# A change to a kernel

A Trainium2 kernel in Tile. Each change is traced through the code before it is run; then its result is given, and at the end why.

## The inputs

From the reference program:

~~~python
D_MODEL = 1024
BATCH = 1
SEQ = 512
DEPTH = 1
BRANCH_WIDTH = D_MODEL
N_BRANCH = 3
EPS = 1e-6
NEG_INF = -1e30
FORCED = 1e4
LRU_WIDTH = BRANCH_WIDTH
LRU_BLOCKS = 8
LRU_BLOCK = LRU_WIDTH // LRU_BLOCKS
CONV_WIDTH = 4
LRU_C = 8.0
NSA_HEADS = 16
NSA_KV_HEADS = 4
NSA_GROUP = NSA_HEADS // NSA_KV_HEADS
NSA_HEAD_DIM = BRANCH_WIDTH // NSA_HEADS
NSA_WIDTH = NSA_HEADS * NSA_HEAD_DIM
CMP_BLOCK = 32
CMP_STRIDE = 16
CMP_HIDDEN = 256
SLC_BLOCK = 64
SLC_TOP_N = 8
SLC_Q_BLOCK = 64
WINDOW = 256
Q_BLOCK = 128
GLA_HEADS = 4
GLA_KEY_WIDTH = D_MODEL // 2
GLA_VALUE_WIDTH = BRANCH_WIDTH
GLA_DK = GLA_KEY_WIDTH // GLA_HEADS
GLA_DV = GLA_VALUE_WIDTH // GLA_HEADS
GLA_GATE_RANK = 16
GLA_TAU = 16.0
GLA_CHUNK = 32
REL_BUCKETS = 32
REL_MAX_EXACT = 16
REL_MAX_DIST = 128
D_FF = -(-8 * D_MODEL // (3 * 256)) * 256
IN_WIDTH = sum(IN_SIZES)
kernel_name = "hybrid_rglru_nsa_gla_block"
_drawn_inputs = setup_inputs
def setup_inputs(seed: int = 0) -> dict:
    key = jax.random.key(seed)
    ks = jax.random.split(key, 20)
    f32 = jnp.float32
    def nrm(k, shape, scale):
        return jax.random.normal(k, shape, f32) * scale
    u = jax.random.uniform(ks[8], (DEPTH, LRU_WIDTH), f32, 0.9, 0.999)
    s = u ** (1.0 / LRU_C)
    return {
        "x": nrm(ks[0], (BATCH, SEQ, D_MODEL), 1.0),
        "rel_table": nrm(ks[1], (REL_BUCKETS, NSA_HEADS), 0.5),
        "norm_g": 1.0 + nrm(ks[2], (DEPTH, 4, D_MODEL), 0.05),
        "w_in": nrm(ks[3], (DEPTH, D_MODEL, IN_WIDTH), D_MODEL ** -0.5),
        "conv_w": nrm(ks[4], (DEPTH, CONV_WIDTH, LRU_WIDTH), CONV_WIDTH ** -0.5),
        "conv_b": nrm(ks[5], (DEPTH, LRU_WIDTH), 0.01),
        "lru_w_gates": nrm(ks[6], (DEPTH, 2, LRU_BLOCKS, LRU_BLOCK, LRU_BLOCK), LRU_BLOCK ** -0.5),
        "lru_b_gates": nrm(ks[7], (DEPTH, 2, LRU_WIDTH), 0.01),
        "lru_lambda": jnp.log(s) - jnp.log1p(-s),
        "cmp_pos": nrm(ks[9], (DEPTH, 2, CMP_BLOCK, NSA_HEAD_DIM), 0.1),
        "cmp_w1": nrm(ks[10], (DEPTH, 2, CMP_BLOCK * NSA_HEAD_DIM, CMP_HIDDEN), (CMP_BLOCK * NSA_HEAD_DIM) ** -0.5),
        "cmp_w2": nrm(ks[11], (DEPTH, 2, CMP_HIDDEN, NSA_HEAD_DIM), CMP_HIDDEN ** -0.5),
        "gla_wa2": nrm(ks[12], (DEPTH, GLA_GATE_RANK, GLA_KEY_WIDTH), GLA_GATE_RANK ** -0.5),
        "gla_ba": 1.0 + nrm(ks[13], (DEPTH, GLA_KEY_WIDTH), 0.5),
        "gla_norm": 1.0 + nrm(ks[14], (DEPTH, GLA_DV), 0.05),
        "w_branch": nrm(ks[15], (DEPTH, N_BRANCH, BRANCH_WIDTH, D_MODEL), BRANCH_WIDTH ** -0.5),
        "w_out": nrm(ks[16], (DEPTH, D_MODEL, D_MODEL), D_MODEL ** -0.5),
        "w_ffn_in": nrm(ks[17], (DEPTH, D_MODEL, 2 * D_FF), D_MODEL ** -0.5),
        "w_ffn_out": nrm(ks[18], (DEPTH, D_FF, D_MODEL), D_FF ** -0.5),
    }
def setup_inputs(seed=0):
    import zlib
    import numpy as np
    out = dict(_drawn_inputs(seed))
    spreads = {}
    factors = {'lru_b_gates': 31.647}
    for name, (base, spread) in spreads.items():
        noise = np.random.default_rng([zlib.crc32(name.encode()), seed]).standard_normal(out[name].shape)
        drawn = base * np.exp(spread * noise) if base else spread * noise
        out[name] = __import__('jax').numpy.asarray(drawn.astype(out[name].dtype))
    for name, factor in factors.items():
        out[name] = (out[name] * factor).astype(out[name].dtype)
    return out
~~~

## The kernel

This version passes the check below. Parts that the changes do not touch are left out, as marked.

~~~python
import math
from contextlib import ExitStack
import numpy as np
import concourse.bass as bass
import concourse.tile as tile
from concourse import mybir
from concourse._compat import with_exitstack
F32 = mybir.dt.float32
F32R = mybir.dt.float32r
I32 = mybir.dt.int32
AF = mybir.ActivationFunctionType
OP = mybir.AluOpType
AX = mybir.AxisListType
PSUM = bass.MemoryType.PSUM
DRAM = bass.MemoryType.DRAM
S, D, DFF = 512, 1024, 2816
TB = S // 128
# ... lines 18 to 20 left out
G, R, HD = 4, 4, 64
NCMP = 31
CH = 32
GELU_C = math.sqrt(2.0 / math.pi)
LRU_X, LRU_G, NSA_Q, NSA_KV = 0, 1024, 2048, 3072
NSA_GATE, GLA_Q, GLA_K, GLA_V, GLA_OG, GLA_LR, MERGE = 4608, 4656, 5168, 5680, 6704, 7728, 7744
INW = 10816
K_CMP, V_CMP, K_SLC, V_SLC, K_WIN, V_WIN = (NSA_KV + 256 * i for i in range(6))
JMAX = 511
# ... lines 30 to 38 stand in the diff
    n = np.maximum(dist, 0)
    nf = np.maximum(n, 16).astype(np.float32)
    large = 16 + (np.log(nf / np.float32(16)) / np.float32(math.log(8)) * np.float32(16)).astype(np.int32)
    return np.where(n < 16, n, np.minimum(large, 31))
def bias_select():
    d1 = JMAX - np.arange(LINE)
    d2 = WMAX - np.arange(WLINE)
    b1 = np.where(d1 >= 0, rel_bucket(d1), 32)
# ... lines 47 to 50 left out
def hybrid_block_kernel(ctx, tc, x, rel_table, norm_g, w_in, conv_w, conv_b, lru_w_gates, lru_b_gates,
# ... lines 52 to 54 left out
    v_, a_, g_, pe, sy = nc.vector, nc.scalar, nc.gpsimd, nc.tensor, nc.sync
    def dap(t, off, ap):
        return bass.AP(tensor=t.tensor, offset=t.offset + off, ap=[list(p) for p in ap])
    def f(t):
        return t.bitcast(F32)
    consts = ctx.enter_context(tc.tile_pool(name="consts", bufs=1))
    wpool = ctx.enter_context(tc.tile_pool(name="wpool", bufs=3))
    dram = ctx.enter_context(tc.tile_pool(name="dram", bufs=1, space=DRAM))
    state = {"lo": 0}
    def load_raw(aps, tag="wraw"):
        raw = wpool.tile([128, 1024], F32, name="wraw")
        for sel_, ap in aps:
            sy.dma_start(sel_(raw), ap)
        return raw
    def split_w(raw, lo_eng):
        hi = wpool.tile([128, 1024], F32R, name="whi")
        lo = wpool.tile([128, 1024], F32R, name="wlo")
        a_.copy(hi, raw)
        lo_eng.tensor_tensor(lo, raw, f(hi), op=OP.subtract)
        return hi, lo
    lo_engines = {"v": [v_], "g": [g_], "vg": [v_, g_]}
# ... lines 76 to 80 left out
    def piece(w, off, width, segs, kh):
        aps = []
        p = 0
        for c, n in segs:
            aps.append((lambda t, p=p, n=n: t.rearrange("p (k c) -> p k c", k=4)[:, :, p:p + n],
                        dap(w, off + kh * 512 * width + c, [[width, 128], [128 * width, 4], [1, n]])))
            p += n
        hi, lo = split_w(load_raw(aps), lo_eng())
        return hi.rearrange("p (k c) -> p k c", k=4), lo.rearrange("p (k c) -> p k c", k=4)
    def chunk(w, off, width, segs):
        return [piece(w, off, width, segs, kh) for kh in range(2)]
    def mm3(ps, lh, ll, rh, rl, first, last):
        pe.matmul(ps, lh, rh, start=first, stop=False)
# ... lines 94 to 114 stand in the diff
                mm3(ps[tb], ah[:, kk, t], al[:, kk, t], h[:, k], l[:, k],
                    kk == 0 and tb % 2 == 0, kk == 7 and tb % 2 == 1)
                if k % 2:
                    yield
    def gemm_t(ch, act, pools=None):
        ps = psum_t(pools)
        for kh in range(2):
            (h, l), (ah, al) = ch[kh], act
            for part_ in (h, l):
                for n in range(2):
                    c = slice(n * 128, n * 128 + 128)
                    for k in range(4):
                        kk = kh * 4 + k
                        pe.matmul(ps[n], part_[:, k, c], ah[:, kk], start=kk == 0 and part_ is h,
                                  stop=kk == 7 and part_ is l)
                        if part_ is h:
                            pe.matmul(ps[n], h[:, k, c], al[:, kk], start=False, stop=False)
        return ps
    def gemm_tok(ch, act):
        ps = psum_tok()
        for kh in range(2):
            for _ in steps_tok(ps, ch[kh], kh, act):
                pass
        return ps
    ident = consts.tile([128, 128], F32)
    ii = consts.tile([128, 64], F32)
    blkmask = consts.tile([128, 4], F32)
# ... lines 142 to 145 left out
    g_.memset(ident, 1.0)
    g_.affine_select(ident, ident, pattern=[[1, 128]], compare_op=OP.is_equal, fill=0.0, base=0, channel_multiplier=-1)
    v_.memset(cst[:, 0:1], EPS)
    v_.memset(cst[:, 1:2], 1.0)
    hp = ctx.enter_context(tc.tile_pool(name="hp", bufs=1))
    hh = hp.tile([128, 8, S], F32R, name="hh")
    hl = hp.tile([128, 8, S], F32R, name="hl")
    hT = (hh, hl)
    def rstd_of(ss, n, pool):
        w = ss.shape[1]
# ... lines 156 to 158 left out
        v_.tensor_scalar(m, ss, 1.0 / n, EPS, op0=OP.mult, op1=OP.add)
# ... lines 160 to 166 left out
        v_.tensor_scalar(t, t, -0.5, 1.5, op0=OP.mult, op1=OP.add)
        v_.tensor_tensor(r, r, t, op=OP.mult)
        return r
    def transpose_split(src, tb, dst, pool, tag):
        dh, dl = dst
        for q4 in range(2):
            ps = pool.tile([128, 4, 128], F32, name="tps", tag=tag)
            for j in range(4):
                ft = q4 * 4 + j
                pe.transpose(ps[:, j], src[:, ft * 128:(ft + 1) * 128], ident)
            o_h = dh[:, q4 * 4:q4 * 4 + 4, tb * 128:(tb + 1) * 128]
            o_l = dl[:, q4 * 4:q4 * 4 + 4, tb * 128:(tb + 1) * 128]
# ... lines 179 to 188 stand in the diff
    mo = tc.tile_pool(name="mo", bufs=1, side="right")
    mo_pool = mo.__enter__()
    line_d = dram.tile([16, LINE + WLINE], F32, name="line_d")
    with tc.tile_pool(name="pre", bufs=1) as pp:
        xts = [pp.tile([128, D], F32, name=f"xt{tb}") for tb in range(TB)]
        for tb in range(TB):
            sy.dma_start(xts[tb], x[0, tb * 128:(tb + 1) * 128, :])
        g8 = pp.tile([8, 128], F32, name="g8")
        a_.dma_start(g8, dap(norm_g, 0, [[128, 8], [1, 128]]))
        wz = pp.tile([128, 128], F32, name="wz")
        v_.memset(wz, 0.0)
        a_.activation(cst[:, 2:3], cst[:, 0:1], AF.Sqrt)
        gp8 = po.tile([128, 128], F32, name="gp8", tag="o")
        for i in range(WARM):
            pe.matmul(gp8, wz, wz, start=True, stop=True)
# ... lines 204 to 210 stand in the diff
            a_.activation(jk, xt, AF.Square, accum_out=ss)
            rs = rstd_of(ss, D, pp)
            v_.tensor_scalar(xt, xt, rs[:, 0:1], None, op0=OP.mult)
            for ft in range(8):
                pe.transpose(tps[ft][:, tb * 128:(tb + 1) * 128], xt[:, ft * 128:(ft + 1) * 128], ident)
        for ft in range(8):
            a_.activation(hh[:, ft], tps[ft], AF.Copy, scale=g0[:, ft:ft + 1])
            v_.scalar_tensor_tensor(hl[:, ft], tps[ft], g0[:, ft:ft + 1], f(hh[:, ft]), op0=OP.mult, op1=OP.subtract)
    def small_consts(pp):
        v_.tensor_tensor(ii, ident[:, 0:64], ident[:, 64:128], op=OP.add)
        b32 = pp.tile([128, 4], F32, name="b32")
        b32b = pp.tile([128, 4], F32, name="b32b")
        g_.iota(b32, pattern=[[-32, 4]], base=0, channel_multiplier=1, allow_small_or_imprecise_dtypes=True)
        v_.tensor_scalar(b32b, b32, 0.0, None, op0=OP.is_ge)
        v_.tensor_scalar(b32, b32, 32.0, None, op0=OP.is_lt)
        v_.tensor_tensor(blkmask, b32, b32b, op=OP.mult)
        pi = pp.tile([128, 1], F32, name="pi")
# ... lines 228 to 237 stand in the diff
        sy.dma_start(pr[32:40], dap(conv_b, 0, [[128, 8], [1, 128]]))
        sy.dma_start(pr[40:48], dap(lru_lambda, 0, [[128, 8], [1, 128]]))
        sy.dma_start(pr[48:64], dap(lru_b_gates, 0, [[128, 16], [1, 128]]))
        sy.dma_start(pr[64:68], dap(gla_ba, 0, [[128, 4], [1, 128]]))
        tb33 = pp.tile([33, 16], F32, name="tb33")
        v_.memset(tb33, NEG)
        sy.dma_start(tb33[0:32], rel_table)
        selt = []
        for c0, n in ((0, LINE), (LINE, WLINE)):
            t = pp.tile([33, n], F32, name="selt", tag="bias", bufs=NBIAS)
            sy.dma_start(t, sel[:, c0:c0 + n])
            selt.append(t)
        return ws, pr, tb33, selt
    def small_params(pp, ws, pr, tb33, selt):
        pps = pt.tile([128, 128], F32, name="pps", tag="pt")
        pe.transpose(pps, pr, ident)
        v_.tensor_copy(par, pps)
        for (c0, n), t in zip(((0, LINE), (LINE, WLINE)), selt):
            line = pp.tile([16, n], F32, name="line", tag="bias", bufs=NBIAS)
            for c in range(0, n, 512):
                m = min(512, n - c)
                lps = pt.tile([128, 512], F32, name="lps", tag="pt")
                pe.matmul(lps[:16, :m], tb33, t[:, c:c + m], start=True, stop=True)
                v_.tensor_copy(line[:, c:c + m], lps[:16, :m])
            sy.dma_start(line_d[:, c0:c0 + n], line)
    def small_proj(pp, ws):
        w2 = pp.tile([128, 8, 128], F32R, name="ws2", tag="p1", bufs=NP1)
        v_.tensor_copy(w2[:, :, 0:64], ws)
        v_.tensor_tensor(w2[:, :, 64:128], ws, f(w2[:, :, 0:64]), op=OP.subtract)
        sps = pa.tile([128, S], F32, name="sps", tag="a")
        for k in range(8):
            pe.matmul(sps, w2[:, k], hh[:, k], start=k == 0, stop=False)
            pe.matmul(sps, w2[:, k], hl[:, k], start=False, stop=k == 7)
        lr = pp.tile([16, S], F32, name="lr", tag="t_o", bufs=2)
        a_.copy(lr, sps[64:80])
        v_.tensor_tensor(lr, lr, sps[0:16], op=OP.add)
        v_.memset(f(smallT), 0.0)
        v_.tensor_copy(smallT[0:16], lr)
# ... lines 276 to 282 stand in the diff
        a_.activation(gates, gps[:, :, 16:64], AF.Sigmoid)
    actx = ExitStack()
    yb = yf.tile([128, 2, R, S], F32, name="yf")
    M = mo_pool.tile([128, 8, S], F32, name="M")
    w1s = [M.rearrange("p k (j c) -> p (k j) c", j=2), yb.rearrange("p g r (j c) -> p (g r j) c", j=2)]
    def load_w1(kind):
        for j8 in range(2):
            sy.dma_start(w1s[kind][:, j8 * 8:j8 * 8 + 8],
# ... lines 291 to 300 stand in the diff
            for gi in range(2):
                for u in range(2):
                    (a_.copy if u else v_.tensor_copy)(x2[u * 64:u * 64 + 64, 2 * gp + gi],
                                                       pv[gi * 64:gi * 64 + 64, :, u])
    def cmp_blocks(kind, x2):
        pos = par[:, 68 + 16 * kind:84 + 16 * kind]
        xp = []
        for jh in range(2):
            t = ap_.tile([128, 8, G, 32], F32, name="xp", tag="p1", bufs=NP1)
            v_.memset(t[:, :, :, 31:32], 0.0)
            for g in range(G):
                src = x2[:, g].rearrange("p (c j) -> p c j", j=8)
                v_.tensor_tensor(t[:, :, g, 0:31].rearrange("p j c -> p c j"), src[:, jh:jh + 31],
                                 pos[:, None, jh * 8:jh * 8 + 8].to_broadcast([128, 31, 8]), op=OP.add)
            xp.append(t)
        return xp
    def cmp_hid(kind, xp, hid, part):
        w1 = w1s[kind]
        for j4 in part:
            for hb in range(2):
                for jj in range(4):
                    j = j4 * 4 + jj
                    pe.matmul(hid[hb], w1[:, j, hb * 128:hb * 128 + 128],
                              xp[j // 8][:, j % 8].rearrange("p g c -> p (g c)"), start=j == 0, stop=j == 15)
# ... lines 325 to 331 stand in the diff
            a_.activation(sq, sq, AF.Tanh, scale=GELU_C)
            v_.scalar_tensor_tensor(ge[:, hb], sq, 1.0, hid[hb], op0=OP.add, op1=OP.mult)
        return ge
    def cmp_out(kind, ge):
        w2t = ap_.tile([128, 2, 128], F32, name="w2t")
        for d2 in range(2):
            sy.dma_start(w2t[:, :, d2 * 64:d2 * 64 + 64],
                         dap(cmp_w2, kind * 256 * 64, [[64, 128], [128 * 64, 2], [1, 64]]))
        if kind == 0:
            ps = pa.tile([128, 128], F32, name="kcps", tag="a")
            for hb in range(2):
# ... lines 343 to 374 stand in the diff
        def load():
            if len(pcs) < len(todo):
                jb, kh = todo[len(pcs)]
# ... lines 378 to 440 stand in the diff
            sl2, oc, ow = slice(S, S + 32 + nw), 0, 32
        else:
# ... lines 443 to 615 stand in the diff
    mp = mctx.enter_context(tc.tile_pool(name="mp", bufs=1))
    def split_y(src):
        yh = yp.tile([128, 8, S], F32R, name="yh")
        yl = yp.tile([128, 8, S], F32R, name="yl")
        for k in range(8):
            a_.copy(yh[:, k], src[:, k])
            v_.tensor_tensor(yl[:, k], src[:, k], f(yh[:, k]), op=OP.subtract)
        return yh, yl
    def branch_chunk(i, col):
        if i != 1:
            return chunk(w_branch, i * D * D, D, [(col, 256)])
        res = []
        for gp in range(2):
            aps = []
            for gi in range(2):
                aps.append((lambda t, gi=gi: t[gi * 64:gi * 64 + 64].rearrange("p (k c) -> p k c", k=4),
                            dap(w_branch, D * D + (gp * 512 + gi * 256) * D + col,
                                [[D, 64], [64 * D, 4], [1, 256]])))
            hi, lo = split_w(load_raw(aps), lo_eng())
            res.append((hi.rearrange("p (k c) -> p k c", k=4), lo.rearrange("p (k c) -> p k c", k=4)))
        return res
    def merge(i, Y, last=None, cs=range(4)):
        for c in cs:
            if i == 1:
                sgs = [M[:, 2 * c], M[:, 2 * c + 1]]
                for sg in sgs:
                    a_.activation(sg, sg, AF.Sigmoid)
            else:
                gch = chunk(w_in, 0, INW, [(MERGE + i * D + c * 256, 256)])
                sgs = [mp.tile([128, S], F32, name="sg", bufs=2) for _ in range(2)]
                for sg, ps in zip(sgs, gemm_t(gch, hT)):
                    a_.activation(sg, ps, AF.Sigmoid)
            for j, ps in enumerate(gemm_t(branch_chunk(i, c * 256), Y)):
                k = 2 * c + j
                v_.tensor_tensor(sgs[j], sgs[j], ps, op=OP.mult)
                if i == 1:
                    continue
                (v_ if last else g_).tensor_tensor(M[:, k], M[:, k], sgs[j], op=OP.add)
                if last:
                    a_.copy(last[0][:, k], M[:, k])
                    v_.tensor_tensor(last[1][:, k], M[:, k], f(last[0][:, k]), op=OP.subtract)
    lctx = ExitStack()
    lp = lctx.enter_context(tc.tile_pool(name="lru", bufs=1))
    ya = mp.tile([128, 8, S], F32, name="ya")
    wa = mp.tile([128, 512], F32R, name="wa", tag="sg", bufs=2)
    wr = mp.tile([16, 512], F32, name="wr", tag="sg", bufs=2)
    sy.dma_start(wr, gla_wa2[0])
    v_.memset(f(wa), 0.0)
    for r in (0, 64):
        a_.copy(wa[r:r + 16], wr)
    v_.tensor_tensor(wa[32:48], wr, f(wa[0:16]), op=OP.subtract)
    def log1p_small(e, pool, w):
# ... lines 668 to 670 left out
        v_.tensor_scalar(u, e, 1.0, None, op0=OP.add)
        a_.activation(l, u, AF.Ln)
        v_.tensor_scalar(u, u, -1.0, None, op0=OP.add)
        v_.tensor_scalar(m, u, 0.0, None, op0=OP.is_equal)
        v_.tensor_tensor(u, u, m, op=OP.add)
        v_.reciprocal(u, u)
        v_.tensor_tensor(u, u, l, op=OP.mult)
        v_.tensor_tensor(u, u, m, op=OP.max)
        v_.tensor_tensor(u, u, e, op=OP.mult)
# ... lines 680 to 685 left out
    v_.tensor_tensor(e8, sn8, lam, op=OP.min)
    a_.activation(e8, e8, AF.Exp)
    l8 = log1p_small(e8, lp, 8)
    v_.scalar_tensor_tensor(sp8, sn8, 0.0, l8, op0=OP.max, op1=OP.add)
    v_.tensor_scalar(sn8, sp8, -8.0, None, op0=OP.mult)
    v_.tensor_scalar(sp8, sp8, 8.0, None, op0=OP.mult)
    def lru_x(cp):
        xch_ = chunk(w_in, 0, INW, [(LRU_X + cp * 256, 256)])
        cts = (2 * cp, 2 * cp + 1)
# ... lines 695 to 697 left out
        for j, ps in enumerate(gemm_t(xch_, hT)):
# ... lines 699 to 702 left out
            v_.tensor_scalar(xc[:, j], xa[:, 3:], w(3), par[:, 32 + cts[j]:33 + cts[j]], op0=OP.mult, op1=OP.add)
# ... lines 704 to 711 left out
        for kk in range(2):
# ... lines 713 to 717 left out
        v_.tensor_tensor(gwl, raw, f(gwh), op=OP.subtract)
        ga = lp.tile([128, 2, S], F32, name="ga", bufs=2)
        for j, ps in enumerate(gemm_t(gch_, hT)):
# ... lines 721 to 733 left out
        g_.tensor_tensor(g2, ga, ga, op=OP.mult)
        v_.tensor_scalar(g2, g2, 0.044715, 1.0, op0=OP.mult, op1=OP.add)
        g_.tensor_tensor(g2, g2, ga, op=OP.mult)
        for j, ct in enumerate(cts):
            a_.activation(th[:, j], rr[:, j], AF.Tanh, scale=sp8[:, ct:ct + 1])
        a_.activation(g2, g2, AF.Tanh, scale=GELU_C)
        for j, ct in enumerate(cts):
            a_.activation(rr[:, j], rr[:, j], AF.Exp, scale=sn8[:, ct:ct + 1])
        g_.tensor_tensor(ii_, ii_, xc, op=OP.mult)
        a2 = lp.tile([128, 2, S], F32, name="a2")
        v_.tensor_tensor(a2, rr, rr, op=OP.mult)
        v_.scalar_tensor_tensor(a2, a2, 1.0, th, op0=OP.add, op1=OP.mult)
        a_.activation(a2, a2, AF.Sqrt)
        v_.tensor_tensor(ii_, ii_, a2, op=OP.mult)
        v_.scalar_tensor_tensor(ga, g2, 1.0, ga, op0=OP.add, op1=OP.mult)
# ... lines 749 to 752 left out
    for cp in range(4):
# ... lines 754 to 763 left out
    gp_ = gctx.enter_context(tc.tile_pool(name="gla", bufs=1))
# ... lines 765 to 783 left out
        ps = pa.tile([128, S], F32, name="zps", tag="a") if h < 2 else pt.tile([128, S], F32, name="zps", tag="pt")
# ... lines 785 to 788 left out
        a_.activation(e, ps, AF.Abs, bias=ba)
        v_.tensor_scalar(m, ps, ba, 0.0, op0=OP.add, op1=OP.min)
        zs.append((e, m))
    for e, m in zs:
        a_.activation(e, e, AF.Exp, scale=-1.0)
    for e, m in zs:
        a_.activation(e, e, AF.Ln, bias=cst[:, 1:2])
    for h, (e, m) in enumerate(zs):
        g_.tensor_tensor(e, m, e, op=OP.subtract)
        v_.tensor_tensor_scan(BB[h], cmask, e, 0.0, op0=OP.mult, op1=OP.add)
    merge(1, Yb, cs=ZC)
    def gla_head(h, Yc):
# ... lines 801 to 807 left out
        a_.activation(eb, B, AF.Exp, scale=1 / 16)
        a_.activation(en, B, AF.Exp, scale=-1 / 16)
        g_.tensor_tensor(ee.rearrange("p (n c) -> p n c", c=CH), Bc[:, :, 31:32].to_broadcast([128, 16, CH]), Bc,
                         op=OP.subtract)
        a_.activation(ee, ee, AF.Exp, scale=1 / 16)
        d = eb.rearrange("p (b n c) -> p b n c", b=4, c=CH)[:, :, :, 31]
        QT = gp_.tile([128, 4, 7, CH], F32, name="qt")
        QS = gp_.tile([128, 4, 4, CH], F32, name="qs")
# ... lines 816 to 820 left out
        v_.tensor_tensor(KT, psk, en, op=OP.mult)
        v_.tensor_tensor(KE, psk, ee, op=OP.mult)
# ... lines 823 to 835 left out
        ps = pa.tile([128, 4, 128], F32, name="atps", tag="a")
# ... lines 837 to 853 left out
        for tb, ps in enumerate(gemm_tok(vch, hT)):
            a_.copy(V[:, tb], ps)
        tps = pt.tile([128, 3, 128], F32, name="kst", tag="pt")
# ... lines 857 to 860 left out
        ST = gp_.tile([128, 3, 256], F32, name="st")
# ... lines 862 to 881 left out
        for tb, ps in enumerate(gemm_tok(och, hT)):
            sg = gp_.tile([128, 256], F32, name="gsg", bufs=2)
# ... lines 884 to 912 left out
    def wo_piece(i):
        hf, c, kh = i // 4, i // 2 % 2, i % 2
# ... lines 915 to 924 left out
    def wo_use(ps, i, tb):
        t = slice(tb * 128, tb * 128 + 128)
        c, kh = i // 2 % 2, i % 2
# ... lines 928 to 934 left out
        for hf, ps in enumerate(pss):
# ... lines 936 to 948 left out
    def wo_psum():
        return [pg.tile([128, 512], F32, name="gps", tag="g") for _ in range(2)]
    h2 = [hp.tile([128, 8, S], F32R, name=n) for n in ("hh", "hl")]
    wo = []
    pss = [wo_psum(), wo_psum()]
    for i in range(8):
        wo.append(wo_piece(i))
        for tb in range(2):
            wo_use(pss[tb][i // 4], i, tb)
    mixes = [out_norm(tb, pss[tb]) for tb in range(2)]
    for tb in (2, 3):
        ps = wo_psum()
# ... lines 961 to 967 left out
    c0, c1 = ffn_chunk(0), ffn_chunk(1)
    pss = [[pg.tile([128, S], F32, name="gps", tag="g") for _ in range(2)] for _ in range(2)]
# ... lines 970 to 988 left out
    fp = ctx.enter_context(tc.tile_pool(name="ffn", bufs=1))
    NF = DFF // 128
    ah = fp.tile([128, NF, S], F32R, name="ah")
    al = fp.tile([128, NF, S], F32R, name="al")
    def ffn_act(j, ps, pu):
        sg = fp.tile([128, S], F32, name="fsg", bufs=2)
        a_.activation(sg, ps, AF.Silu)
        v_.tensor_tensor(sg, sg, pu, op=OP.mult)
# ... lines 997 to 1003 left out
    with tc.tile_pool(name="facc", bufs=1, space=PSUM) as fa, tc.tile_pool(name="fin", bufs=1) as fi:
# ... lines 1005 to 1021 left out
        for hf in range(2):
# ... lines 1023 to 1030 left out
        for tb in range(TB):
# ... lines 1032 to 1044 left out
_INS = ['x', 'rel_table', 'norm_g', 'w_in', 'conv_w', 'conv_b', 'lru_w_gates', 'lru_b_gates', 'lru_lambda', 'cmp_pos', 'cmp_w1', 'cmp_w2', 'gla_wa2', 'gla_ba', 'gla_norm', 'w_branch', 'w_out', 'w_ffn_in', 'w_ffn_out']
_OUTS = [((1, 512, 1024), 'float32')]
def kernel(**inputs):
# ... lines 1048 to 1053 left out
    feed = [(name, inputs[name]) for name in _INS] + [("sel", bias_select())]
    for name, a in feed:
        a = np.ascontiguousarray(a)
        arrays[f"in_{name}_dram"] = a
        args.append(nc.dram_tensor(f"in_{name}_dram", a.shape, _mybir.dt.from_np(a.dtype), kind="ExternalInput").ap())
    for i, (shape, dtype) in enumerate(_OUTS):
        dt = _mybir.dt.from_np(np.dtype(dtype))
        args.append(nc.dram_tensor(f"out_{i}_dram", shape, dt, kind="ExternalOutput").ap())
# ... lines 1062 to 1065 left out
~~~

## The check

Each version is built for the chip and then run in the instruction-level simulator with its race detector on. The run must end, and the outputs must be finite and agree with the reference within bounds. A version can fail by a data race, a semaphore race, a deadlock, NaN or inf, wrong values, a read of memory that it has not written, or a refusal by the build. The simulator fills memory that was never written with NaN and refuses most reads of bytes that still belong to an earlier tile. Tile gives a tile its slot at its first write; tiles of one tag take their slots in the order in which the code first writes them, while other ready work may be reordered; a deadlock over slots is found when the kernel is built.

## Change 1, to the kernel above

~~~diff
--- before.py
+++ after.py
@@ -30,9 +30,9 @@
 LINE = 640
 WARM = 14
 ZC = (2, 3)
-ORDER = "sos"
-RATE = [0.8, 0.8, 0.8, 0.8]
-NBIAS, NP1, NP2 = 4, 4, 3
+QORD = (0, 3, 1, 2)
+RATE = 4.6
+NQ, NP1, NP2, NPSB, NBIAS = 4, 3, 3, 5, 4
 WMAX = 383
 WLINE = 512
 def rel_bucket(dist):
@@ -94,21 +94,21 @@
         pe.matmul(ps, lh, rl, start=False, stop=False)
         pe.matmul(ps, ll, rh, start=False, stop=last)
     def psum_t(pools=None):
-        return [p.tile([128, S], F32, name="gps", tag=t) for p, t in (pools or ((pg, "g"), (pg, "g")))]
+        return [p.tile([128, S], F32, name="gps", tag=t) for p, t in (pools or gpools)]
     def psum_tok():
-        ps = [pg.tile([128, 2, 256], F32, name="gps", tag="g") for _ in range(2)]
+        ps = [p.tile([128, 2, 256], F32, name="gps", tag=t) for p, t in gpools]
         return [ps[tb // 2][:, tb % 2] for tb in range(TB)]
-    def steps_t(ps, pc_, kh, act):
-        (h, l), (ah, al) = pc_, act
-        for n in range(2):
-            c = slice(n * 128, n * 128 + 128)
+    def steps_t(ps, pcs, n, act):
+        ah, al = act
+        c = slice(n * 128, n * 128 + 128)
+        for kh, (h, l) in enumerate(pcs):
             for k in range(4):
-                mm3(ps[n], h[:, k, c], l[:, k, c], ah[:, kh * 4 + k], al[:, kh * 4 + k],
+                mm3(ps, h[:, k, c], l[:, k, c], ah[:, kh * 4 + k], al[:, kh * 4 + k],
                     kh + k == 0, kh * 4 + k == 7)
                 yield
-    def steps_tok(ps, pc_, kh, act):
+    def steps_tok(ps, pc_, kh, act, tbs=range(TB)):
         (h, l), (ah, al) = pc_, act
-        for tb in range(TB):
+        for tb in tbs:
             t = slice(tb * 128, tb * 128 + 128)
             for k in range(4):
                 kk = kh * 4 + k
@@ -179,10 +179,11 @@
             a_.copy(o_h, ps)
             v_.tensor_tensor(o_l, ps, f(o_h), op=OP.subtract)
     psum_ctx = ExitStack()
-    pg = psum_ctx.enter_context(tc.tile_pool(name="pg", bufs=2, space=PSUM))
-    pa = psum_ctx.enter_context(tc.tile_pool(name="pa", bufs=3, space=PSUM))
+    pg = psum_ctx.enter_context(tc.tile_pool(name="pg", bufs=1, space=PSUM))
+    pa = psum_ctx.enter_context(tc.tile_pool(name="pa", bufs=4, space=PSUM))
     pt = psum_ctx.enter_context(tc.tile_pool(name="pt", bufs=2, space=PSUM))
     po = psum_ctx.enter_context(tc.tile_pool(name="po", bufs=1, space=PSUM))
+    gpools = [(pg, "g"), (po, "o")]
     smallT = consts.tile([128, S], F32R)
     gates = consts.tile([128, TB, 48], F32)
     yf = ctx.enter_context(tc.tile_pool(name="yf", bufs=1, side="right"))
@@ -204,7 +205,7 @@
         pe.transpose(gp8[:, 0:8], g8, ident[0:8, 0:8])
         v_.tensor_copy(g0, gp8[:, 0:8])
         tps = [p.tile([128, S], F32, name="tps", tag=t) for p, t in
-               ((pg, "g"), (pg, "g"), (pt, "pt"), (pt, "pt"), (pa, "a"), (pa, "a"), (pa, "a"), (po, "o"))]
+               ((pg, "g"), (pa, "a"), (pt, "pt"), (pt, "pt"), (pa, "a"), (pa, "a"), (pa, "a"), (po, "o"))]
         for tb, xt in enumerate(xts):
             ss = pp.tile([128, 1], F32, name=f"ss{tb}")
             jk = pp.tile([128, D], F32, name="jk")
@@ -228,10 +229,10 @@
         g_.iota(pi, pattern=[[0, 1]], base=96, channel_multiplier=-1, allow_small_or_imprecise_dtypes=True)
         v_.tensor_scalar(validc, pi, 0.0, None, op0=OP.is_ge)
     def small_inputs(pp):
-        ws = pp.tile([128, 8, 64], F32, name="ws", tag="psb", bufs=3)
+        ws = pp.tile([128, 8, 64], F32, name="ws", tag="psb", bufs=NPSB)
         sy.dma_start(ws[:, :, 0:16], dap(w_in, GLA_LR, [[INW, 128], [128 * INW, 8], [1, 16]]))
         sy.dma_start(ws[:, :, 16:64], dap(w_in, NSA_GATE, [[INW, 128], [128 * INW, 8], [1, 48]]))
-        pr = pp.tile([128, 128], F32, name="pr", tag="psb", bufs=3)
+        pr = pp.tile([128, 128], F32, name="pr", tag="psb", bufs=NPSB)
         v_.memset(pr, 0.0)
         sy.dma_start(pr[68:100], dap(cmp_pos, 0, [[128, 32], [1, 128]]))
         sy.dma_start(pr[0:32], dap(conv_w, 0, [[128, 32], [1, 128]]))
@@ -276,7 +277,7 @@
         v_.tensor_copy(smallT[32:48], lr)
         v_.tensor_tensor(smallT[64:80], lr, f(smallT[0:16]), op=OP.subtract)
         gps = pt.tile([128, TB, 64], F32, name="gtps", tag="pt")
-        srev = pp.tile([128, TB, 128], F32, name="srev", tag="psb", bufs=3)
+        srev = pp.tile([128, TB, 128], F32, name="srev", tag="psb", bufs=NPSB)
         v_.tensor_copy(srev, sps.rearrange("p (b c) -> p b c", b=TB)[:, :, ::-1])
         for tb in range(TB):
             pe.matmul(gps[:, tb], srev[:, tb], ii, start=True, stop=True)
@@ -291,10 +292,11 @@
                          dap(cmp_w1, kind * 2048 * 256 + j8 * 1024 * 256, [[256, 128], [128 * 256, 8], [1, 256]]))
     ap_ = actx.enter_context(tc.tile_pool(name="att", bufs=1))
     KW = 2 * S + 64
-    KH = [ap_.tile([128, 2, KW], F32R, name=f"kh{i}") for i in range(2)]
+    KH = [ap_.tile([128, KW], F32R, name=f"kh{i}") for i in range(2)]
     KL = [ap_.tile([128, KW], F32R, name=f"kl{i}") for i in range(2)]
     VV = [ap_.tile([128, TB, 256], F32, name=f"vv{i}") for i in range(2)]
-    VC = [ap_.tile([64, 2, HD], F32, name=f"vc{i}") for i in range(G)]
+    VC = ap_.tile([128, G, HD], F32, name="vc")
+    PC = [ap_.tile([128, 128], F32, name=f"pc{i}") for i in range(TB)]
     def cmp_in(ch, x2):
         for gp, ps in enumerate(gemm_t(ch, hT)):
             pv = ps.rearrange("p (t u) -> p t u", u=2)
@@ -325,7 +327,7 @@
     def cmp_mlp(kind, hid):
         ge = ap_.tile([128, 2, 128], F32, name="ge", tag="t_o", bufs=2)
         for hb in range(2):
-            sq = ap_.tile([128, 128], F32, name="gsq", tag="psb", bufs=3)
+            sq = ap_.tile([128, 128], F32, name="gsq", tag="psb", bufs=NPSB)
             a_.activation(sq, hid[hb], AF.Square)
             v_.tensor_scalar(sq, sq, 0.044715, 1.0, op0=OP.mult, op1=OP.add)
             v_.tensor_tensor(sq, sq, hid[hb], op=OP.mult)
@@ -343,32 +345,18 @@
                 pe.matmul(ps, w2t[:, hb], ge[:, hb], start=hb == 0, stop=hb == 1)
             pv = ps.rearrange("p (g c) -> p g c", g=G)
             for gp in range(2):
-                for c0 in (S, 2 * S + 32):
-                    o = KH[gp][:, :, c0:c0 + 32]
-                    a_.mul(o, pv[:, 2 * gp:2 * gp + 2], 0.5)
-                    for gi in range(2):
-                        r = slice(gi * 64, gi * 64 + 64)
-                        v_.scalar_tensor_tensor(KL[gp][r, c0:c0 + 32], pv[r, 2 * gp + gi], 0.5, f(o[r, gi]),
-                                                op0=OP.mult, op1=OP.subtract)
+                for gi in range(2):
+                    r = slice(gi * 64, gi * 64 + 64)
+                    o, o2 = [t[r, S:2 * S + 64].rearrange("p (u c) -> p u c", u=2)[:, :, 0:32] for t in (KH[gp], KL[gp])]
+                    src = pv[r, 2 * gp + gi][:, None, :].to_broadcast([64, 2, 32])
+                    a_.mul(o, src, 0.5)
+                    v_.scalar_tensor_tensor(o2, src, 0.5, f(o), op0=OP.mult, op1=OP.subtract)
         else:
-            ps = pa.tile([64, G, HD], F32, name="vcps", tag="a")
-            gr = ap_.tile([128, 2, G, 2, 32], F32, name="gr", tag="p1", bufs=NP1)
+            ps = pa.tile([128, HD], F32, name="vcps", tag="a")
             for hb in range(2):
-                v_.tensor_copy(gr[:, hb], ge[:, hb].rearrange("p (g c) -> p g c", g=G)[:, :, None, :]
-                               .to_broadcast([128, G, 2, 32]))
-            for g in range(G):
-                for hb in range(2):
-                    pe.matmul(ps[:, g], gr[:, hb, g].rearrange("p r c -> p (r c)"), w2t[:, hb, 0:64],
-                              start=hb == 0, stop=hb == 1)
-            for g in range(G):
-                v_.scalar_tensor_tensor(VC[g], ps[:, g][:, None, :].to_broadcast([64, 2, HD]), 0.5,
-                                        blkmask[0:64, 0:2, None].to_broadcast([64, 2, HD]),
-                                        op0=OP.mult, op1=OP.mult)
-    def job(segs, evac, tok=False):
-        return segs, evac, tok
-    def do(jb):
-        segs, evac, tok = jb
-        evac((gemm_tok if tok else gemm_t)(chunk(w_in, 0, INW, segs), hT))
+                pe.matmul(ps, ge[:, hb], w2t[:, hb, 0:64], start=hb == 0, stop=hb == 1)
+            v_.scalar_tensor_tensor(VC, ps[:, None, :].to_broadcast([128, G, HD]), 0.5,
+                                    blkmask[:, :, None].to_broadcast([128, G, HD]), op0=OP.mult, op1=OP.mult)
     def feed(jobs):
         todo = [(jb, kh) for jb in jobs for kh in range(2)]
         pcs = []
@@ -378,63 +366,79 @@
                 pcs.append(piece(w_in, 0, INW, jb[0], kh))
         load()
         load()
+        load()
         yield
-        for i, (jb, kh) in enumerate(todo):
-            segs, evac, tok = jb
-            if kh == 0:
-                ps = psum_tok() if tok else psum_t()
-            load()
-            yield from (steps_tok if tok else steps_t)(ps, pcs[i], kh, hT)
-            if kh:
-                evac(ps)
+        for i, (segs, evac, tok) in enumerate(jobs):
+            two = pcs[2 * i:2 * i + 2]
+            for n in range(2):
+                ps = pg.tile([128, S], F32, name="gps", tag="g")
+                if tok:
+                    pv = ps.rearrange("p (b c) -> p b c", b=2)
+                    tbs = (2 * n, 2 * n + 1)
+                    both = {tb: pv[:, tb % 2] for tb in tbs}
+                    st = (steps_tok(both, two[kh], kh, hT, tbs) for kh in range(2))
+                    for kh, it in enumerate(st):
+                        yield from it
+                        if n:
+                            load()
+                else:
+                    for k, _ in enumerate(steps_t(ps, two, n, hT)):
+                        yield
+                        if n and k % 4 == 3:
+                            load()
+                evac(ps, n)
+    def k_evac(gp):
+        def evac(ps, n):
+            c = slice((0, S + 32)[n], (S, 2 * S + 32)[n])
+            a_.copy(KH[gp][:, c], ps)
+            v_.tensor_tensor(KL[gp][:, c], ps, f(KH[gp][:, c]), op=OP.subtract)
+        return evac
     def k_job(gp):
-        def evac(pss):
-            for c0, ps in zip((0, S + 32), pss):
-                for gi in range(2):
-                    r, r2 = slice(gi * 64, gi * 64 + 64), slice(64 - gi * 64, 128 - gi * 64)
-                    o = KH[gp][:, gi, c0:c0 + S]
-                    a_.copy(o[r], ps[r])
-                    v_.tensor_copy(o[r2], ps[r])
-                    v_.tensor_tensor(KL[gp][r, c0:c0 + S], ps[r], f(o[r]), op=OP.subtract)
-        return job([(K_SLC + gp * 128, 128), (K_WIN + gp * 128, 128)], evac)
+        return [(K_SLC + gp * 128, 128), (K_WIN + gp * 128, 128)], k_evac(gp), False
     def v_job(gp):
-        def evac(pss):
-            for tb, ps in enumerate(pss):
-                a_.copy(VV[gp][:, tb], ps)
-        return job([(V_SLC + gp * 128, 128), (V_WIN + gp * 128, 128)], evac, True)
+        def evac(ps, n):
+            a_.copy(VV[gp][:, 2 * n:2 * n + 2], ps.rearrange("p (b c) -> p b c", b=2) if len(ps.shape) == 2 else ps)
+        return [(V_SLC + gp * 128, 128), (V_WIN + gp * 128, 128)], evac, True
     qs_ = {}
-    def q_job(g):
-        gi = g % 2
-        rh, rl = slice(gi * 64, gi * 64 + 64), slice(64 - gi * 64, 128 - gi * 64)
-        def evac(pss):
-            q = qs_[g] = ap_.tile([128, R, S], F32R, name="q", bufs=2)
-            for j, ps in enumerate(pss):
-                for u in range(2):
-                    s = ps[u * 64:u * 64 + 64].rearrange("p (b c) -> p b c", b=TB)[:, :, ::-1]
-                    qv = q[:, 2 * j + u].rearrange("p (b c) -> p b c", b=TB)
-                    a_.mul(qv[rh], s, HD ** -0.5)
-                    v_.scalar_tensor_tensor(qv[rl], s, HD ** -0.5, f(qv[rh]), op0=OP.mult, op1=OP.subtract)
-        return job([(NSA_Q + g * 256, 256)], evac)
+    def q_job(gp, r2):
+        def evac(ps, n):
+            q = qs_[gp, 2 * r2 + n] = ap_.tile([128, 2, S], F32R, name="q", bufs=NQ)
+            src = ps.rearrange("p (b c) -> p b c", b=TB)[:, :, ::-1]
+            qh, ql = [q[:, i].rearrange("p (b c) -> p b c", b=TB) for i in range(2)]
+            a_.mul(qh, src, HD ** -0.5)
+            v_.scalar_tensor_tensor(ql, src, HD ** -0.5, f(qh), op0=OP.mult, op1=OP.subtract)
+        return [(NSA_Q + (2 * gp + gi) * 256 + r * 64, 64) for r in (2 * r2, 2 * r2 + 1) for gi in range(2)], evac, False
     def gate_job(c):
-        def evac(pss):
-            for j, ps in enumerate(pss):
-                (v_.tensor_copy if j else a_.copy)(M[:, 2 * c + j], ps)
-        return job([(MERGE + D + c * 256, 256)], evac)
+        def evac(ps, n):
+            (v_.tensor_copy if n else a_.copy)(M[:, 2 * c + n], ps)
+        return [(MERGE + D + c * 256, 256)], evac, False
+    def do(jb):
+        segs, evac, tok = jb
+        ch = chunk(w_in, 0, INW, segs)
+        if tok:
+            ps = [p.tile([128, 2, 256], F32, name="gps", tag=t) for p, t in gpools]
+            both = [ps[tb // 2][:, tb % 2] for tb in range(TB)]
+            for kh in range(2):
+                for _ in steps_tok(both, ch[kh], kh, hT):
+                    pass
+        else:
+            ps = gemm_t(ch, hT)
+        for n in range(2):
+            evac(ps[n], n)
     state["ev"] = 0
-    def load_bias(g, r, tile_=None):
-        h = g * R + r
-        b = ap_.tile([128, S + 384], F32, name="bias", bufs=NBIAS) if tile_ is None else tile_
-        base = h * (LINE + WLINE)
-        sy.dma_start(b[:, 0:S], dap(line_d, base, [[1, 128], [1, S]]))
-        sy.dma_start(b[:, S:S + 384], dap(line_d, base + LINE, [[1, 128], [1, 384]]))
-        biases[g, r] = b
+    def load_bias(gp, r):
+        for gi in range(2):
+            b = ap_.tile([128, S + 384], F32, name="bias", bufs=NBIAS)
+            base = ((2 * gp + gi) * R + r) * (LINE + WLINE)
+            sy.dma_start(b[:, 0:S], dap(line_d, base, [[1, 128], [1, S]]))
+            sy.dma_start(b[:, S:S + 384], dap(line_d, base + LINE, [[1, 128], [1, 384]]))
+            biases[gp, r, gi] = b
     def dims(qb):
         nw = min(qb + 1, 3) * 128
         return (qb + 1) * 128, nw, (qb + 1) * 128 - nw
-    def att_scores(g, qb, rp, ppp):
-        gp, gi = divmod(g, 2)
-        half = slice(gi * 64, gi * 64 + 64)
-        kh, kl, q = KH[gp][:, gi], KL[gp], qs_[g]
+    HALF = [slice(gi * 64, gi * 64 + 64) for gi in range(2)]
+    def att_scores(gp, r, qb):
+        kh, kl, q = KH[gp], KL[gp], qs_[gp, r]
         n1, nw, k0 = dims(qb)
         qs = slice(qb * 128, qb * 128 + 128)
         if qb < 3:
@@ -443,173 +447,146 @@
             sl2, oc, ow = slice(S + 32 + k0, S + 64 + k0 + nw), nw, 0
         n2 = nw + 32
         nv = 8 * qb + 7
-        r0 = 2 * rp
         p1 = ap_.tile([128, 2, S], F32, name="p1", bufs=NP1)
         p2 = ap_.tile([128, 2, 384], F32, name="p2", bufs=NP2)
-        pc = ap_.tile([128, 2, 32], F32, name="pc", bufs=3)
+        pc = PC[qb]
         mx = ap_.tile([128, 3, 2], F32, name="mx", bufs=3)
         sm = ap_.tile([128, 3, 2], F32, name="sm", bufs=3)
         sc = ap_.tile([128, 3, 2], F32, name="sc", bufs=3)
-        g_.memset(pc, 0.0)
-        for j in range(2):
-            r = r0 + j
-            s1 = pa.tile([128, S], F32, name="s1", tag="a")
-            s2 = pa.tile([128, S], F32, name="s2", tag="a")
-            for s, sl, n in ((s1, slice(0, n1), n1), (s2, sl2, n2)):
-                pe.matmul(s[:, :n], q[:, r, qs], kh[:, sl], start=True, stop=False)
-                pe.matmul(s[:, :n], q[half, r, qs], kl[half, sl], start=False, stop=True)
-            b = biases[g, r]
-            for br, o, s, bb in (
-                    (1, p1[:, j, :n1], s1[:, :n1], b[:, S - n1:S]),
-                    (2, p2[:, j, :nw], s2[:, ow:ow + nw], b[:, S + 384 - nw:S + 384]),
-                    (0, pc[:, j, :nv], s2[:, oc:oc + nv], b[:, 415 - 128 * qb:512:16])):
+        s1, s2 = [[pa.tile([128, S], F32, name=nm, tag="a") for _ in range(2)] for nm in ("s1", "s2")]
+        for s, sl, n in ((s1, slice(0, n1), n1), (s2, sl2, n2)):
+            for i, (qp, kk) in enumerate(((0, kh), (0, kl), (1, kh))):
+                for gi, h in enumerate(HALF):
+                    pe.matmul(s[gi][:, :n], q[h, qp, qs], kk[h, sl], start=i == 0, stop=i == 2)
+        pcv = [pc[:, (2 * gp + gi) * 32:(2 * gp + gi) * 32 + nv] for gi in range(2)]
+        for br in (1, 2, 0):
+            for gi in range(2):
+                b = biases[gp, r, gi]
+                o, s, bb = {1: (p1[:, gi, :n1], s1[gi][:, :n1], b[:, S - n1:S]),
+                            2: (p2[:, gi, :nw], s2[gi][:, ow:ow + nw], b[:, S + 384 - nw:S + 384]),
+                            0: (pcv[gi], s2[gi][:, oc:oc + nv], b[:, 415 - 128 * qb:512:16])}[br]
                 v_.tensor_tensor_reduce(o, s, bb, scale=-1.0, scalar=3e38, op0=OP.add, op1=OP.min,
-                                        accum_out=mx[:, br, j:j + 1])
-                a_.activation(o, o, AF.Exp, scale=-1.0, bias=mx[:, br, j:j + 1], accum_out=sm[:, br, j:j + 1])
-            yield
+                                        accum_out=mx[:, br, gi:gi + 1])
+                a_.activation(o, o, AF.Exp, scale=-1.0, bias=mx[:, br, gi:gi + 1], accum_out=sm[:, br, gi:gi + 1])
         v_.reciprocal(sc, sm)
-        v_.tensor_tensor(sc, sc, gates[:, qb].rearrange("p (b h) -> p b h", b=3)
-                         [:, :, g * R + r0:g * R + r0 + 2], op=OP.mult)
+        h0 = 2 * gp * R + r
+        v_.tensor_tensor(sc, sc, gates[:, qb].rearrange("p (b h) -> p b h", b=3)[:, :, h0:h0 + R + 1:R], op=OP.mult)
         if qb == 0:
             v_.tensor_scalar(sc[:, 0], sc[:, 0], validc[:, 0:1], None, op0=OP.mult)
-        for j in range(2):
-            v_.tensor_scalar(p1[:, j, :n1], p1[:, j, :n1], sc[:, 1, j:j + 1], None, op0=OP.mult)
-        w_ = p2[:, :, :nw]
-        g_.tensor_tensor(w_, w_, sc[:, 2][:, :, None].to_broadcast([128, 2, nw]), op=OP.mult)
-        v_.tensor_tensor(pc[:, :, :nv], pc[:, :, :nv], sc[:, 0][:, :, None].to_broadcast([128, 2, nv]), op=OP.mult)
-        ppp.extend((p1, p2, pc))
-        yield
-    opss = {}
-    def att_out(g, qb, rp, ppp):
-        gp, gi = divmod(g, 2)
-        p1, p2, pc = ppp
+        for o, br, n in ((p1[:, :, :n1], 1, n1), (p2[:, :, :nw], 2, nw)):
+            g_.tensor_tensor(o, o, sc[:, br][:, :, None].to_broadcast([128, 2, n]), op=OP.mult)
+        po_ = pc[:, 2 * gp * 32:2 * gp * 32 + 64].rearrange("p (g c) -> p g c", g=2)[:, :, :nv]
+        v_.tensor_tensor(po_, po_, sc[:, 0][:, :, None].to_broadcast([128, 2, nv]), op=OP.mult)
+        return p1, p2, pc
+    def att_turn(gp, r, qb, probs, out):
+        p1, p2, pc = probs
         n1, nw, k0 = dims(qb)
-        r0 = 2 * rp
-        if rp == 0:
-            opss[0] = po.tile([128, R, 128], F32, name="ops", tag="o")
-        ops = opss[0]
-        left = [("s", kb) for kb in range(qb + 1)] + ([("c", 0)] if qb < 3 else [])
-        right = [("w", kb) for kb in range(k0 // 128, qb + 1)] + [("c", 1)]
-        def tr(i):
-            both = [(hf, lst[i], i, len(lst)) for hf, lst in ((0, left), (1, right)) if i < len(lst)]
+        blocks = [("s", kb) for kb in range(qb + 1)] + [("w", kb) for kb in range(k0 // 128, qb + 1)] + [("c", 0)]
+        for u in range(0, len(blocks), 2):
             tps = pt.tile([128, 2, 2, 128], F32, name="ptp", tag="pt")
-            psb = ap_.tile([128, 2, 2, 128], F32, name="psb", bufs=3)
-            for hf, (kind, kb), _, _ in both:
+            psb = ap_.tile([128, 2, 2, 128], F32, name="psb", bufs=NPSB)
+            w = 0
+            for j, (kind, kb) in enumerate(blocks[u:u + 2]):
                 if kind == "c":
-                    if hf:
-                        pe.transpose(tps[0:64, 1, 0], pc.rearrange("p r c -> p (r c)"), ident)
-                    continue
-                src = p1[:, :, kb * 128:kb * 128 + 128] if kind == "s" else \
-                    p2[:, :, kb * 128 - k0:kb * 128 - k0 + 128]
-                for j in range(2):
-                    pe.transpose(tps[:, hf, j], src[:, j], ident)
+                    pe.transpose(tps[:, j, 0], pc, ident)
+                    w += 128
+                else:
+                    src = p1[:, :, kb * 128:kb * 128 + 128] if kind == "s" else \
+                        p2[:, :, kb * 128 - k0:kb * 128 - k0 + 128]
+                    for gi in range(2):
+                        pe.transpose(tps[:, j, gi], src[:, gi], ident)
+                    w += 256
+                out.append((kind, kb, psb[:, j]))
             state["ev"] += 1
             cp = a_.copy if state["ev"] % EV == 0 else v_.tensor_copy
-            if both[-1][1][0] != "c":
-                cp(psb, tps)
-            else:
-                if both[0][1][0] != "c":
-                    cp(psb[:, 0], tps[:, 0])
-                v_.tensor_copy(psb[0:64, 1, 0], tps[0:64, 1, 0])
-            return both, psb
-        def pv(both, psb):
-            for hf, (kind, kb), i_, n_ in both:
-                oo = ops[hf * 64:hf * 64 + 64, r0:r0 + 2]
-                last = rp == 1 and i_ == n_ - 1
+            cp(psb.rearrange("p j g c -> p (j g c)")[:, :w], tps.rearrange("p j g c -> p (j g c)")[:, :w])
+            yield
+    opss = {}
+    def att_out(gp, r, qb, blocks):
+        first, last = qb == QORD[0], qb == QORD[-1]
+        if first:
+            opss[0] = po.tile([128, S], F32, name="ops", tag="o")
+        ops = opss[0]
+        for i, (kind, kb, p) in enumerate(blocks):
+            for gi, h in enumerate(HALF):
                 if kind == "c":
-                    js = (kb,) if qb < 3 else (0, 1)
-                    for j in js:
-                        pe.matmul(oo[:, j], VC[g][:, j], psb[0:64, 1, 0], start=False, stop=last and j == js[-1])
+                    v, m = VC[:, 2 * gp + gi], p[:, 0]
                 else:
                     c = (0 if kind == "s" else 128) + gi * 64
-                    pe.matmul(oo, VV[gp][:, kb, c:c + 64], psb[:, hf], start=rp == 0 and i_ == 0, stop=last)
-        n = max(len(left), len(right))
-        t = tr(0)
-        for i in range(n):
-            nxt = tr(i + 1) if i + 1 < n else None
-            yield
-            pv(*t)
-            t = nxt
-        if rp == 1:
-            half = slice(gi * 64, gi * 64 + 64)
-            t_o = ap_.tile([64, R, 128], F32, name="t_o", bufs=2)
-            a_.copy(t_o, ops[64:128])
-            v_.tensor_tensor(yb[half, gp, :, qb * 128:qb * 128 + 128], ops[0:64, :, ::-1], t_o[:, :, ::-1], op=OP.add)
-    x2 = ap_.tile([128, 2, G, S // 2], F32, name="x2", tag="q", bufs=2)
+                    v, m = VV[gp][:, kb, c:c + 64], p[:, gi]
+                pe.matmul(ops[h, qb * 128:qb * 128 + 128], v, m, start=first and i == 0,
+                          stop=last and i == len(blocks) - 1)
+        if last:
+            v_.tensor_copy(yb[:, gp, r].rearrange("p (b c) -> p b c", b=TB),
+                           ops.rearrange("p (b c) -> p b c", b=TB)[:, :, ::-1])
+    x2 = [ap_.tile([128, G, S // 2], F32, name="x2", tag="q", bufs=NQ) for _ in range(2)]
     ck = chunk(w_in, 0, INW, [(K_CMP, 256)])
     ws, pr, tb33, selt = small_inputs(ap_)
     load_w1(0)
     small_consts(ap_)
-    cmp_in(ck, x2[:, 0])
+    cmp_in(ck, x2[0])
     small_params(ap_, ws, pr, tb33, selt)
     hids = [[pa.tile([128, 128], F32, name="hid", tag="a") for _ in range(2)]]
-    cmp_in(chunk(w_in, 0, INW, [(V_CMP, 256)]), x2[:, 1])
+    cmp_in(chunk(w_in, 0, INW, [(V_CMP, 256)]), x2[1])
     load_w1(1)
-    xp0 = cmp_blocks(0, x2[:, 0])
+    xp0 = cmp_blocks(0, x2[0])
     cmp_hid(0, xp0, hids[0], (0, 1))
     do(k_job(0))
     cmp_hid(0, xp0, hids[0], (2, 3))
     biases = {}
-    for r in range(R):
+    for r in range(2):
         load_bias(0, r)
     ge0 = cmp_mlp(0, hids[0])
-    xp1 = cmp_blocks(1, x2[:, 1])
+    xp1 = cmp_blocks(1, x2[1])
     do(v_job(0))
     cmp_out(0, ge0)
     hids.append([pa.tile([128, 128], F32, name="hid", tag="a") for _ in range(2)])
     cmp_hid(1, xp1, hids[1], (0, 1))
-    do(q_job(0))
+    do(q_job(0, 0))
     cmp_hid(1, xp1, hids[1], (2, 3))
     ge1 = cmp_mlp(1, hids[1])
     small_proj(ap_, ws)
     cmp_out(1, ge1)
     cfg["lo"] = "g"
-    Mf = M.rearrange("p k t -> p (k t)")
-    for r in range(R):
-        load_bias(1, r, Mf[:, r * 896:r * 896 + 896])
-    work = feed([q_job(1), k_job(1), q_job(2), v_job(1), q_job(3)] + [gate_job(c) for c in range(4)])
+    for t in PC:
+        g_.memset(t, 0.0)
+    work = feed([q_job(0, 1), k_job(1), v_job(1), q_job(1, 0), q_job(1, 1)] + [gate_job(c) for c in range(4)])
     next(work)
-    quota = [0.0]
-    def filler(rate):
-        def fill():
-            quota[0] += rate
-            while quota[0] >= 1:
-                quota[0] -= 1
+    its = [(gp, r, qb) for gp in range(2) for r in range(R) for qb in QORD]
+    probs, turned = {}, {}
+    quota = 0.0
+    with tc.manual_schedule(engines={mybir.EngineType.PE}):
+        for i in range(len(its) + 2):
+            if i < len(its):
+                gp, r, qb = its[i]
+                probs[i] = att_scores(*its[i])
+                if qb == QORD[-1] and gp * R + r + 2 < 2 * R:
+                    load_bias(*divmod(gp * R + r + 2, R))
+            if i >= 2:
+                att_out(*its[i - 2], turned.pop(i - 2))
+            quota += RATE
+            n = int(quota)
+            quota -= n
+            for _ in range((n + 1) // 2):
                 next(work, None)
-        return fill
-    prev = None
-    for g in range(G):
-        fill = filler(RATE[g])
-        for qb in range(TB):
-            for rp in range(2):
-                ppp = []
-                sg = att_scores(g, qb, rp, ppp)
-                og = att_out(*prev) if prev else iter(())
-                for st in ORDER:
-                    next(sg if st == "s" else og, None)
-                    fill()
-                for _ in og:
-                    fill()
-                for _ in sg:
-                    pass
-                prev = (g, qb, rp, ppp)
-                if g == 0 and qb == 3:
-                    for r in (2 * rp, 2 * rp + 1):
-                        load_bias(2, r)
-                if g == 2 and qb == 3:
-                    for r in (2 * rp, 2 * rp + 1):
-                        load_bias(3, r)
-    fill = filler(2)
-    for _ in att_out(*prev):
-        fill()
-    for _ in work:
-        pass
+            n -= (n + 1) // 2
+            if 0 < i <= len(its):
+                turned[i - 1] = []
+                for _ in att_turn(*its[i - 1], probs.pop(i - 1), turned[i - 1]):
+                    if n:
+                        n -= 1
+                        next(work, None)
+            for _ in range(n):
+                next(work, None)
+        for _ in work:
+            pass
     actx.close()
     cfg["lo"] = "vg"
     mctx = ExitStack()
     psum_ctx.close()
     psum_ctx = ExitStack()
     pg = psum_ctx.enter_context(tc.tile_pool(name="pg2", bufs=4, space=PSUM))
+    gpools = [(pg, "g"), (pg, "g")]
     pa = psum_ctx.enter_context(tc.tile_pool(name="pa2", bufs=2, space=PSUM))
     pt = psum_ctx.enter_context(tc.tile_pool(name="pt2", bufs=2, space=PSUM))
     yp = mctx.enter_context(tc.tile_pool(name="yp", bufs=1))
~~~

### Trace

1. The hunks in order.
 - Constants: `QORD`, `RATE = 4.6`, and counts `NQ, NP1, NP2, NPSB, NBIAS = 4, 3, 3, 5, 4`.
 - `psum_t`, `psum_tok`: draw from `gpools`. `steps_t` now does one output half over both pieces; `steps_tok` takes a list of token blocks.
 - PSUM pools: pg 1, pa 4, pt 2, po 1.
 - Startup `tps`: one tile moves from pg to pa.
 - `psb` tag: 5 slots.
 - Attention tiles: KH loses its group dimension, VC becomes one tile, PC is new.
 - `cmp_out`: both copies of the compressed keys are written through one rearranged view; VC uses a block mask.
 - `feed`, the jobs, `do`, `load_bias`: work by output half, by head pair.
 - `att_scores`, `att_turn`, `att_out`: two groups of one pair per step, rows 0-63 and 64-127.
 - Driver: a manual PE schedule over 32 steps; `gpools` is rebound later.

2. PSUM banks. 1+4+2+1 = 8 one-bank slots, which is the whole of PSUM. The startup list uses pg 1, pa 4, pt 2, po 1, eight tiles in eight slots. `gp8` takes po first and is read by `v_.tensor_copy(g0, gp8[:, 0:8])` before the last `tps` needs that slot. The count fits.

3. `steps_t` and `steps_tok`. For a plain half, `kh + k == 0` starts once and seven later k-tiles accumulate. For token blocks 0 and 1 in one bank, start is `kk == 0 and tb % 2 == 0`. Block 0 clears the bits of the bank; block 1 at columns 256-511 finds them clear and overwrites, and the second `kh` adds. This is the first idiom the Trainium skill's PSUM page allows: one clear per bank, then disjoint columns.

4. `feed` and its three weight slots. Is a fourth piece loaded while its slot is still needed? Pieces 0, 1, 2 are loaded at the start. In job 0, half n=0 reads pieces 0 and 1. In n=1, the load at `k % 4 == 3` follows the fourth step, so every use of piece 0 precedes the load of piece 3. At k=7 piece 1 is finished and piece 4 loads. The token form loads after each `kh` of n=1, equally late. No cycle arises.

5. The q slots. `x2` takes two of four slots, `q_job(0, 0)` the other two. `q_job(0, 1)` takes the `x2` slots, whose readers `cmp_blocks` are already emitted. `q_job(1, 0)` first evacuates after 16+16+16+8 = 56 steps, about trip 12 at 4.6 a trip; it needs q(0,0), last read at trip 3. `q_job(1, 1)` ends at step 80, about trip 17, needing q(0,3), last read at trip 15. First use of q(1,2) is trip 24. The order holds.

6. `psb`. Query block 3 has 4 slc + 3 win + 1 cmp = 8 blocks, so 4 tiles. In a trip, `att_out` of i-2 precedes `att_turn` of i-1, so at most 4 tiles are live of 5. Each copy writes `w` columns, and a compressed block only reads `p[:, 0]`, which lies inside them.

7. Compressed keys in `cmp_out`. KH has `KW = 2 * S + 64` = 1088 columns. The old loop was `for c0 in (S, 2 * S + 32)`, so copies at 512-543 and 1056-1087. The new view is `t[r, S:2 * S + 64].rearrange("p (u c) -> p u c", u=2)[:, :, 0:32]`. The slice 512:1088 has 576 columns, so u=2 gives c=288. The two windows are 512-543 and 800-831. Does anything else put data at 1056-1087? `k_evac` writes `slice((0, S + 32)[n], (S, 2 * S + 32)[n])`, that is 0-511 and 544-1055. KH and KL have no further printed writer, and no memset of either is printed. Columns 1056-1087 therefore stay unwritten in both tiles, for both gp.

8. Are those columns read? For qb < 3 the slice is `slice(S, S + 32 + nw)`; at qb=0 that is 512-671, all written. For qb=3, `dims` gives n1=512, nw=384, k0=128, and `slice(S + 32 + k0, S + 64 + k0 + nw)` is 672-1087, 416 columns, with `oc, ow = nw, 0`. So `pe.matmul(s[gi][:, :n], q[h, qp, qs], kk[h, sl], ...)` streams 1056-1087 of KH and KL, and `s2[gi][:, oc:oc + nv]` takes columns 384-414 as the compressed scores. `QORD = (0, 3, 1, 2)` puts this at the second trip, gp=0, r=0. The read is certain on every schedule: it covers either never-written bytes or bytes left from a tile of the closed `pre` pool.

9. Second effect of the same view. For gp=0, `do(k_job(0))` comes before `cmp_out(0, ge0)`, so columns 800-831 of the window keys (keys 256-287) are overwritten by compressed keys. For gp=1, `k_job(1)` runs later from `feed` and writes those columns again. That alone would give wrong window scores for gp=0, but at query block 2 or 3, and block 3 already reads the unwritten columns.

10. Remaining score path. The row halves of one step write different tiles, `s[0]` and `s[1]`, so no two row tiles share a bank; s1 and s2 fill the four pa slots. The PSUM readers are VectorE and ScalarE. The `g_.tensor_tensor` on p1 and p2 has only SBUF operands, which suits GpSimd's lack of PSUM access.

11. `att_out`. The start at `first and i == 0` clears two quadrants for gi=0 and the other two for gi=1. Blocks 3, 1, 2 write disjoint 128-column ranges with clear bits, so they overwrite and then add. PC holds zeros for gp=1 during gp=0, and afterwards old gp=0 values meet `blkmask` zeros in VC. Closed by `blkmask[:, :, None]`.

12. Space. KH falls by 8704 bytes in all, p1 by one 4096-byte slot, while psb grows by two 2048-byte slots and PC adds 2048. No growth.

13. Weighing. The slot cycles, banks and start flags close. The view in `cmp_out` places the second compressed copy at 800 in place of 1056, and trip 1 (query block 3) reads 1056-1087 of KH and KL without a writer. NaN scores could be how it shows, and the overwritten window keys would give finite errors, but the access to unwritten or stale bytes comes first. The forecast is a refused or unwritten read at the second attention step.

Verdict before the run: it reads memory that it has not written, or goes out of bounds (chance of passing: 3 in 100).

### Result

The version read memory that it had not written, or went out of bounds.

~~~text
RuntimeError: Attempt to read data for sbuf tensor kh0_247 (id: 45) accessed memory that's potentially conflicting with
  - xt1_104 (line 194, id: 18)
~~~

## Trying a fix

Steps 7 and 8 found it: `kh0_247` is `KH[0]`, read at columns 1056-1087 by query block 3 without a writer. `xt1_104`, with line 194 and id 18, is the closed `pre` pool's tile left beneath. The second window needs stride 544, in `KH` and `KL`.

~~~diff
--- before.py
+++ after.py
@@ -348,5 +348,5 @@
                 for gi in range(2):
                     r = slice(gi * 64, gi * 64 + 64)
-                    o, o2 = [t[r, S:2 * S + 64].rearrange("p (u c) -> p u c", u=2)[:, :, 0:32] for t in (KH[gp], KL[gp])]
+                    o, o2 = [t[r, S:2 * S + 64].rearrange("p (u c) -> p u c", c=32)[:, 0:18:17, :] for t in (KH[gp], KL[gp])]
                     src = pv[r, 2 * gp + gi][:, None, :].to_broadcast([64, 2, 32])
                     a_.mul(o, src, 0.5)
~~~

The 576 columns split into 18 groups of 32; groups 0 and 17 start at 512 and 1056. Both tiles then have every column written, and window keys 256-287 stay intact. The shape remains two by 32, so the broadcast source fits, and no tile grows. The remaining risk is the stepped slice on a middle dimension, or a later fault in the manual PE order that the refused read hid; recounted slots and banks show none. Chance of passing: 88 in 100.

The patched version passed the check.

The pass agrees with both windows now lying where they are read, 512-543 by query blocks 0 to 2 and 1056-1087 by query block 3, and the stepped middle slice is accepted. The patch cures the fault for `KH` and `KL` in one line, adds no ordering and gives up no part of the change. The window keys kept at 800-831 were not tested alone, and the patched version was not run on a chip. A loop over `c0 in (S, 2 * S + 32)` would mend it too.

## Why change 1 failed

The check's rule decides the case: most reads of bytes that still belong to an earlier tile are refused, and this matmul operand's is one of them. The replaced kernel was protected by `for c0 in (S, 2 * S + 32)`, whose second pass filled the last 32 columns that query block 3 reads.

A chip would compute compressed scores from stale bytes and window scores from overwritten keys, wrong by the code alone (not run).

The trace in hindsight. The forecast was right, and steps 7 and 8 decided it; their recount holds.

Step 8 left open "never-written bytes or bytes left from a tile of the closed `pre` pool"; the message settles it for `KH[0]`. Step 9's second fault, the overwritten window keys, is real in the code but was not run alone; the patched version lacks it, since its second copy moves off 800-831. Step 7's "no further printed writer" rests on printed lines only, and the runs agree with it.

To carry over. When several explicit column offsets are merged into one rearranged view, compute the half width from the sliced length and compare each window's columns with the old offsets and with the columns later read. A slice that starts at the first window does not, when split in two with `u=2`, keep the spacing that the whole tile split in two would have.
